# Expert phase of the fused block: deeper staging of early peer_v blocks, and the hand-over from the first 42 expert blocks to the next 32

A Trainium2 kernel in raw Bass, reviewed for correctness before it was run.

## The reference

~~~python
import math
import jax, jax.numpy as jnp
from jax import lax
import numpy as np
D_MODEL = 1024
BATCH = 1
SEQ = 256
DEPTH = 1
GRID_W = 64
WIN_H = 8
WIN_W = 16
NA_HEADS = 8
NA_HEAD_DIM = 64
NA_WIDTH = NA_HEADS * NA_HEAD_DIM
SG_GROUPS = 4
SG_GROUP_DIM = 128
SG_WIDTH = SG_GROUPS * SG_GROUP_DIM
SG_CHUNK = 128
IN_COLS = 3 * NA_WIDTH + 2 * SG_WIDTH + 2 * D_MODEL
PEER_HEADS = 8
PEER_N_KEYS = 128
PEER_N_EXPERTS = PEER_N_KEYS * PEER_N_KEYS
PEER_KEY_DIM = 256
PEER_HALF = PEER_KEY_DIM // 2
PEER_TOPK = 16
PEER_BLOCK = 128
DN_ALPHA = (2 * DEPTH) ** 0.25
DN_BETA = (8 * DEPTH) ** -0.25
LN_EPS = 1e-5
kernel_name = "hybrid_natten_sgu_peer_deepnorm"
def layer_norm(x, g, b):
    xf = x.astype(jnp.float32)
    mu = jnp.mean(xf, axis=-1, keepdims=True)
    xc = xf - mu
    var = jnp.mean(xc * xc, axis=-1, keepdims=True)
    y = xc * lax.rsqrt(var + LN_EPS)
    return (y * g.astype(jnp.float32) + b.astype(jnp.float32)).astype(x.dtype)
def neighbourhood_attention(q, k, v, rpb):
    b, s, h, dh = q.shape
    rows = s // GRID_W
    kh = min(WIN_H, rows)
    kw = WIN_W
    qg = q.reshape(b, rows, GRID_W, h, dh)
    kg = k.reshape(b, rows, GRID_W, h, dh)
    vg = v.reshape(b, rows, GRID_W, h, dh)
    cols = np.arange(GRID_W)
    col_start = np.clip(cols - kw // 2, 0, GRID_W - kw)
    col_idx = col_start[:, None] + np.arange(kw)[None, :]
    dc = col_idx - cols[:, None] + (WIN_W - 1)
    scale = dh ** -0.5
    def row_block(r):
        rs = jnp.clip(r - kh // 2, 0, rows - kh)
        q_r = lax.dynamic_index_in_dim(qg, r, axis=1, keepdims=False)
        k_r = lax.dynamic_slice_in_dim(kg, rs, kh, axis=1)[:, :, col_idx]
        v_r = lax.dynamic_slice_in_dim(vg, rs, kh, axis=1)[:, :, col_idx]
        dr = rs + jnp.arange(kh) - r + (WIN_H - 1)
        bias = rpb[:, dr[None, :, None], dc[:, None, :]]
        logits = jnp.einsum('bqhd,bkqwhd->bhqkw', q_r, k_r).astype(jnp.float32) * scale
        logits = logits + bias.astype(jnp.float32)[None]
        p = jax.nn.softmax(logits.reshape(b, h, GRID_W, kh * kw), axis=-1)
        p = p.reshape(b, h, GRID_W, kh, kw).astype(v.dtype)
        return jnp.einsum('bhqkw,bkqwhd->bqhd', p, v_r)
    out = lax.map(row_block, jnp.arange(rows))
    return out.transpose(1, 0, 2, 3, 4).reshape(b, s, h * dh)
def spatial_gating(u, v, norm_g, norm_b, w_s, b_s):
    b, s, _ = u.shape
    n = s // SG_CHUNK
    v = layer_norm(v, norm_g, norm_b)
    vc = v.reshape(b, n, SG_CHUNK, SG_GROUPS, SG_GROUP_DIM)
    mixed = jnp.einsum('gpq,bnqgc->bnpgc', w_s, vc) + b_s.T[None, None, :, :, None]
    return u * mixed.reshape(b, s, SG_WIDTH)
def peer_layer(x, wq, subkeys1, subkeys2, u_tab, v_tab):
    b, s, d = x.shape
    xb = x.reshape(b * s // PEER_BLOCK, PEER_BLOCK, d)
    def block(xt):
        q = (xt @ wq).reshape(PEER_BLOCK, PEER_HEADS, PEER_KEY_DIM)
        s1 = jnp.einsum('thd,nd->thn', q[..., :PEER_HALF], subkeys1).astype(jnp.float32)
        s2 = jnp.einsum('thd,nd->thn', q[..., PEER_HALF:], subkeys2).astype(jnp.float32)
        v1, i1 = lax.top_k(s1, PEER_TOPK)
        v2, i2 = lax.top_k(s2, PEER_TOPK)
        cand = (v1[..., :, None] + v2[..., None, :]).reshape(PEER_BLOCK, PEER_HEADS, PEER_TOPK * PEER_TOPK)
        vals, pos = lax.top_k(cand, PEER_TOPK)
        e1 = jnp.take_along_axis(i1, pos // PEER_TOPK, axis=-1)
        e2 = jnp.take_along_axis(i2, pos % PEER_TOPK, axis=-1)
        ids = e1 * PEER_N_KEYS + e2
        g = jax.nn.softmax(vals, axis=-1)
        a = jnp.einsum('td,thkd->thk', xt, u_tab[ids])
        hid = (jax.nn.gelu(a.astype(jnp.float32)) * g).astype(xt.dtype)
        return jnp.einsum('thk,thkd->td', hid, v_tab[ids])
    return lax.map(block, xb).reshape(b, s, d)
def setup_inputs(seed: int = 0) -> dict:
    key = jax.random.key(seed)
    ks = jax.random.split(key, 20)
    f32 = jnp.float32
    nrm = lambda k, shp, sc: jax.random.normal(k, shp, f32) * sc
    L = DEPTH
    return {
        "x": nrm(ks[0], (BATCH, SEQ, D_MODEL), 1.0),
        "w_in": nrm(ks[1], (L, D_MODEL, IN_COLS), D_MODEL ** -0.5),
        "na_rpb": nrm(ks[2], (L, NA_HEADS, 2 * WIN_H - 1, 2 * WIN_W - 1), 0.1),
        "sg_norm_g": 1.0 + nrm(ks[3], (L, SG_WIDTH), 0.02),
        "sg_norm_b": nrm(ks[4], (L, SG_WIDTH), 0.02),
        "sg_spatial_w": nrm(ks[5], (L, SG_GROUPS, SG_CHUNK, SG_CHUNK), SG_CHUNK ** -0.5),
        "sg_spatial_b": 1.0 + nrm(ks[6], (L, SG_GROUPS, SG_CHUNK), 0.02),
        "w_branch_na": nrm(ks[7], (L, NA_WIDTH, D_MODEL), NA_WIDTH ** -0.5),
        "w_branch_sg": nrm(ks[8], (L, SG_WIDTH, D_MODEL), SG_WIDTH ** -0.5),
        "w_out": nrm(ks[9], (L, D_MODEL, D_MODEL), DN_BETA * D_MODEL ** -0.5),
        "ln1_g": 1.0 + nrm(ks[10], (L, D_MODEL), 0.02),
        "ln1_b": nrm(ks[11], (L, D_MODEL), 0.02),
        "peer_wq": nrm(ks[12], (L, D_MODEL, PEER_HEADS * PEER_KEY_DIM), D_MODEL ** -0.5),
        "peer_subkeys1": nrm(ks[13], (L, PEER_N_KEYS, PEER_HALF), PEER_HALF ** -0.5),
        "peer_subkeys2": nrm(ks[14], (L, PEER_N_KEYS, PEER_HALF), PEER_HALF ** -0.5),
        "peer_u": nrm(ks[15], (L, PEER_N_EXPERTS, D_MODEL), D_MODEL ** -0.5),
        "peer_v": nrm(ks[16], (L, PEER_N_EXPERTS, D_MODEL), DN_BETA),
        "ln2_g": 1.0 + nrm(ks[17], (L, D_MODEL), 0.02),
        "ln2_b": nrm(ks[18], (L, D_MODEL), 0.02),
    }
def reference(x, w_in, na_rpb, sg_norm_g, sg_norm_b, sg_spatial_w, sg_spatial_b,
              w_branch_na, w_branch_sg, w_out, ln1_g, ln1_b, peer_wq, peer_subkeys1,
              peer_subkeys2, peer_u, peer_v, ln2_g, ln2_b):
    b, s, _ = x.shape
    splits = np.cumsum([NA_WIDTH, NA_WIDTH, NA_WIDTH, SG_WIDTH, SG_WIDTH, D_MODEL]).tolist()
    for l in range(DEPTH):
        proj = x @ w_in[l]
        q, k, v, su, sv, ga, gb = jnp.split(proj, splits, axis=-1)
        hd = (b, s, NA_HEADS, NA_HEAD_DIM)
        y_na = neighbourhood_attention(q.reshape(hd), k.reshape(hd), v.reshape(hd), na_rpb[l])
        y_sg = spatial_gating(jax.nn.gelu(su), jax.nn.gelu(sv), sg_norm_g[l], sg_norm_b[l],
                              sg_spatial_w[l], sg_spatial_b[l])
        merged = jax.nn.sigmoid(ga) * (y_na @ w_branch_na[l]) + jax.nn.sigmoid(gb) * (y_sg @ w_branch_sg[l])
        x = layer_norm(DN_ALPHA * x + merged @ w_out[l], ln1_g[l], ln1_b[l])
        y_peer = peer_layer(x, peer_wq[l], peer_subkeys1[l], peer_subkeys2[l], peer_u[l], peer_v[l])
        x = layer_norm(DN_ALPHA * x + y_peer, ln2_g[l], ln2_b[l])
    return x
_drawn_inputs = setup_inputs
def setup_inputs(seed=0):
    import zlib
    import numpy as np
    out = dict(_drawn_inputs(seed))
    spreads = {}
    factors = {'na_rpb': 2.869,
     'sg_norm_g': 3.716,
     'sg_norm_b': 3.712,
     'sg_spatial_b': 3.512,
     'ln2_g': 2.87,
     'ln2_b': 2.903}
    for name, (base, spread) in spreads.items():
        noise = np.random.default_rng([zlib.crc32(name.encode()), seed]).standard_normal(out[name].shape)
        drawn = base * np.exp(spread * noise) if base else spread * noise
        out[name] = __import__('jax').numpy.asarray(drawn.astype(out[name].dtype))
    for name, factor in factors.items():
        out[name] = (out[name] * factor).astype(out[name].dtype)
    return out
~~~

## The kernel before

This version passed the check below.

Parts that the change does not touch are left out, as marked.

~~~python
import math
import concourse.bass as bass
from concourse import mybir
F32 = mybir.dt.float32
F32R = mybir.dt.float32r
U32 = mybir.dt.uint32
ALU = mybir.AluOpType
ACT = mybir.ActivationFunctionType
AX_X = mybir.AxisListType.X
P = 128
D = 1024
T = 256
TB = T // P
KD = D // P
HEADS, DH = 8, 64
GRID_W, ROWS = 64, T // 64
WIN_H, WIN_W = 8, 16
RPB_W = 2 * WIN_W - 1
RPB_H = 2 * WIN_H - 1
W5 = 512
KW = W5 // P
GROUPS = 4
PH = 8
NK = 128
TOPK = 16
SLOTS = PH * TOPK
NEXP = NK * NK
ALPHA = 2.0 ** 0.25
EPS = 1e-5
LOWEST = -3.0e38
MASKED = -1.0e30
NB = NK
NPRE = 42
NDUR = 32
NEARLY = NPRE + NDUR
BODY = 8
PARTS = 4
PT = T // PARTS
PB = NDUR // PARTS
CHUNKS = ["q", "k", "v", "ga0", "ga1", "gb0", "gb1", "sv", "su", "na", "sg", "o0", "o1", "w0", "w1", "w2", "w3"]
COL0 = {"q": 0, "k": W5, "v": 2 * W5, "su": 3 * W5, "sv": 4 * W5,
        "ga0": 5 * W5, "ga1": 6 * W5, "gb0": 7 * W5, "gb1": 8 * W5}
NHC = 2 * len(CHUNKS)
JOBS = []
for _c, _n in enumerate(CHUNKS):
    if _n in ("na", "sg"):
        JOBS += [(_n + "0", [2 * _c]), (_n + "1", [2 * _c + 1])]
    else:
        JOBS.append((_n, [2 * _c, 2 * _c + 1]))
JOB = {n: j for j, (n, _) in enumerate(JOBS)}
JOB_OF_HC = {h: j for j, (_, hs) in enumerate(JOBS) for h in hs}
LAST_HC = {j: hs[-1] for j, (_, hs) in enumerate(JOBS)}
HC = {n: 2 * c for c, n in enumerate(CHUNKS)}
ATT0 = HC["ga0"]
PICKS_AT = {HC["w2"]: [0, 1], HC["w2"] + 1: [2, 3], HC["w3"]: [4, 5, 6], HC["w3"] + 1: [7, 8, 9]}
PICKED = 10
STEPS = 6 * PH - PICKED + 3 * 2 * TB
Q = 32
NQ = P // Q
def free(ap, *dims, start=0):
    return bass.AP(ap.tensor, ap.offset + start, [list(ap.ap[0]), *[list(d) for d in dims]])
def hybrid_block(nc, x, w_in, na_rpb, sg_norm_g, sg_norm_b, sg_spatial_w, sg_spatial_b, w_branch_na,
                 w_branch_sg, w_out, ln1_g, ln1_b, peer_wq, peer_subkeys1, peer_subkeys2, peer_u,
# ... lines 64 to 66 left out
    def sb(name, shape, at, dt=F32):
        return nc.alloc_sbuf_tensor_at(name, shape, dt, offset=base + int(at))
    ident = sb("ident", [P, P], 0)
    iota = sb("iota", [P, P], 512)
# ... lines 71 to 116 left out
    G = sb("G", [P, NK * T], 25 * K1)
# ... lines 118 to 129 left out
    uT3_lo = sb("uT3_lo", [P, KD, P], 165 * K1, F32R)
    v_hi = sb("v_hi", [P, 2, D], 185 * K1, F32R)
    v_lo = sb("v_lo", [P, 2, D], 193 * K1, F32R)
    act_e = sb("act_e", [P, 2, T], 201 * K1)
    hid_hi = sb("hid_hi", [P, 2, T], 203 * K1, F32R)
# ... lines 135 to 148 left out
    ps = nc.psum_tensor("ps", [P, 8, 512], F32).__enter__()
    def acc(j):
        return ps[:, 2 * (j % 2):2 * (j % 2) + 2, :].rearrange("p a b -> p (a b)")
    names = ["x_in", "rpb_in", "ws_in", "bs_in", "sgn_in", "ln1_in", "sk_in", "ln2_in",
             "w_in0", "w_in1", "w_hi_done", "w_lo_done", "w_used", "acc_free0", "acc_free1",
             "pool_done", "mask_done", "ident_ready", "tp_done", "tp_hi", "tp_lo", "tp_copied", "score_done", "logit_done",
             "max_done", "exp_done", "prob_ready", "probT_done", "probT_copied", "pv_done", "yna_hi_done",
             "yna_lo_done", "gelu_done", "mix_done", "sgln_done", "ysg_done", "ysgT_done", "ysgT_hi_done",
             "ysgT_lo_done", "merged_sum", "mrg_hi_done", "mrg_lo_done", "ln_var", "ln_std", "x1_ready",
             "act_hi_done", "act_lo_done", "key_scores", "sc_copied", "soft_in", "soft_exp", "route_done",
             "routeT_done", "routeT_copied", "onehots", "g_bank", "g_copied", "g_scaled", "settled_mult", "settled_copy",
             "u_in0", "u_in1", "v_in0", "v_in1", "u_read", "u_turned", "uT_hi_done", "uT_lo_done", "v_hi_done",
             "v_lo_done", "a_done", "act_done", "hid_done", "hid_m", "hid_h", "y_done", "z_done", "out_ready",
             "stored", "dve"]
    s = {n: nc.semaphore(n).__enter__() for n in names}
    class Chain:
        def __init__(self, eng, sem):
            self.eng, self.sem, self.n = eng, sem, 0
        def step(self, ins):
            ins.then_inc(self.sem, 1)
            self.n += 1
            return self.n
        def wait(self, n=None):
            self.eng.wait_ge(self.sem, self.n if n is None else n)
    u_dram = peer_u[0]
    v_dram = peer_v[0]
    def chunk_source(n):
        if n in COL0:
            return w_in[0, :, COL0[n]:COL0[n] + W5].rearrange("(p k) n -> p k n", p=P)
        if n in ("na", "sg"):
            w = w_branch_na if n == "na" else w_branch_sg
            return w[0].rearrange("(k p) n -> p k n", p=P)
        c = int(n[1]) * W5
        if n[0] == "w":
            return peer_wq[0, :, c:c + W5].rearrange("(p k) n -> p k n", p=P)
        return w_out[0, :, c:c + W5].rearrange("(k p) n -> p k n", p=P)
    def half_source(hc):
        c = hc // 2
        raw = w_raw[:, c % 2, :]
        if CHUNKS[c] in ("na", "sg"):
            return raw.rearrange("p (k n) -> p k n", k=KW)[:, :, (hc % 2) * W5:(hc % 2 + 1) * W5]
        return raw.rearrange("p (k n) -> p k n", k=KD)[:, (hc % 2) * KW:(hc % 2 + 1) * KW, :]
    blocks = nc.Block()
    block = blocks.__enter__()
    @block.sync
    def _(sp):
        sp.dma_start(xres[:], x[0].rearrange("(b p) d -> p b d", p=P)).then_inc(s["x_in"], 16)
        for c, n in enumerate(CHUNKS):
            if c >= 2:
                sp.wait_ge(s["w_lo_done"], 2 * (c - 1))
            dst = w_raw[:, c % 2, :].rearrange("p (k n) -> p k n", k=KW if n in ("na", "sg") else KD)
            sp.dma_start(dst, chunk_source(n)).then_inc(s[f"w_in{c % 2}"], 16)
            if c == 0:
# ... lines 202 to 204 left out
            if c == 1:
                for h in range(HEADS):
                    for r in range(ROWS):
                        at = (h * RPB_H + WIN_H - ROWS + r) * RPB_W + WIN_W - GRID_W
                        src = bass.AP(na_rpb.tensor, na_rpb.offset + at,
                                      [[1, GRID_W], [RPB_W, ROWS], [1, GRID_W]])
                        b, p0 = r // 2, GRID_W * (r % 2)
# ... lines 212 to 219 left out
        def load_u(b, slot):
            sp.dma_start(u_raw[:, slot, :], u_dram[bass.ds(b * P, P), :]).then_inc(s[f"u_in{slot}"], 16)
        def load_u_squares(b, slot):
            rows = u_dram[bass.ds(b * P, P), :].rearrange("(c i) (a m) -> a i c m", c=NQ, a=NQ)
            for a in range(NQ):
                sp.dma_start(u_raw[a * Q:(a + 1) * Q, slot, :].rearrange("p (c m) -> p c m", c=NQ), rows[a]) \
                    .then_inc(s[f"u_in{slot}"], 16)
        def load_v(b, slot):
            sp.dma_start(v_raw[:, slot, :], v_dram[bass.ds(b * P, P), :]).then_inc(s[f"v_in{slot}"], 16)
        sp.wait_ge(s["mrg_lo_done"], 2)
        for slot in range(2):
            load_u(NB - NPRE + slot, slot)
        with sp.Fori(1, NPRE // 2) as i:
            for slot in range(2):
                sp.wait_ge(s["u_read"], 2 * i + slot - 1)
                load_u(2 * i + (NB - NPRE + slot), slot)
        sp.wait_ge(s["a_done"], NPRE)
        for slot in range(2):
            load_v(NB - NPRE + slot, slot)
        for part in range(PARTS):
            with sp.Fori(0, PB // 2) as i:
                for slot in range(2):
                    sp.wait_ge(s["u_read"], 2 * i + (NPRE + PB * part + slot - 1))
                    load_u(2 * i + (NB - NPRE - PB * (part + 1) + slot), slot)
        sp.wait_ge(s["u_read"], NEARLY - 1)
        load_u(0, 0)
        sp.wait_ge(s["u_read"], NEARLY)
        load_u_squares(1, 1)
        with sp.Fori(1, NPRE // 2) as i:
            for slot in range(2):
                sp.wait_ge(s["v_lo_done"], 4 * i + (2 * slot - 2))
                load_v(2 * i + (NB - NPRE + slot), slot)
        with sp.Fori(0, NDUR // 2) as i:
            for slot in range(2):
                sp.wait_ge(s["v_lo_done"], 4 * i + (2 * NPRE + 2 * slot - 2))
                load_v(2 * i + (NB - NEARLY + slot), slot)
        for slot in range(2):
            if slot == 0:
                sp.wait_ge(s["u_read"], NEARLY + 1)
            else:
                sp.wait_ge(s["u_turned"], 1)
            load_u_squares(2 + slot, slot)
            sp.wait_ge(s["v_lo_done"], 2 * (NEARLY + slot - 1))
            load_v(slot, slot)
        with sp.Fori(1, (NB - NEARLY) // 2 - 1) as i:
            for slot in range(2):
                sp.wait_ge(s["u_turned"], 2 * i + slot)
                load_u_squares(2 * i + (2 + slot), slot)
                sp.wait_ge(s["v_lo_done"], 4 * i + 2 * (NEARLY + slot - 1))
                load_v(2 * i + slot, slot)
        for slot in range(2):
            sp.wait_ge(s["v_lo_done"], 2 * (NB + slot - 3))
            load_v(NB - NEARLY - 2 + slot, slot)
        sp.wait_ge(s["hid_h"], NB)
        sp.dma_start(ln2g[:], ln2_g[0:1, :].broadcast_to([P, D])).then_inc(s["ln2_in"], 16)
        sp.dma_start(ln2b[:], ln2_b[0:1, :].broadcast_to([P, D])).then_inc(s["ln2_in"], 16)
# ... lines 276 to 311 left out
    def _(act):
# ... lines 313 to 372 left out
        for hc in range(NHC + 2):
# ... lines 374 to 379 left out
            for j in range(len(JOBS)):
                if LAST_HC[j] == hc - 1 and not JOBS[j][0].startswith(("na", "sg", "o")):
                    evacuate(j)
            h = hc - ATT0 - 1
            if 0 <= h < HEADS:
                attention_exp(h)
            if 0 <= h - 2 < HEADS:
                copy_probT(h - 2)
            if h - 4 >= 1 and (h - 4) % 2 == 1 and h - 4 < HEADS:
                yna_split((h - 4) // 2)
            if hc == HC["sv"] + 2:
# ... lines 391 to 399 left out
            if hc == HC["w0"]:
                sqrt_var(1, TB)
                split_act(1, 6)
            if HC["w0"] + 3 <= hc and (hc - HC["w0"] - 3) % 2 == 0 and (hc - HC["w0"] - 3) // 2 < 4:
                copy_scores((hc - HC["w0"] - 3) // 2)
        def round_uT(n, banks, dst):
            act.wait_ge(s["u_read"], n + 1)
            act.activation(dst.rearrange("p a b -> p (a b)"), ps[:, banks:banks + 2, :].rearrange("p a b -> p (a b)"),
                           ACT.Copy).then_inc(s["uT_hi_done"], 1)
        def pre_slot(k):
            return uT3_hi[:] if k % 3 == 2 else uT_hi[:, k % 3]
        def pre_six(i, last):
            for k in range(6):
                if not (last and k >= 4):
                    round_uT(6 * i + k + 2, 6 - 4 * (k % 2), pre_slot(k + 2))
                act.wait_ge(s["a_done"], 6 * i + k + 1)
                act.activation(G[:, bass.ds((6 * i + (NB - NPRE + k)) * T, T)], ps[:, k % 2, 0:T],
                               ACT.Gelu_apprx_tanh).then_inc(s["act_done"], 1)
        round_uT(0, 6, pre_slot(0))
        round_uT(1, 2, pre_slot(1))
        with act.Fori(0, NPRE // 6 - 1) as i:
            pre_six(i, False)
        act.wait_ge(s["soft_in"], 1)
        act.activation(gw[:].rearrange("p a b -> p (a b)"), gw[:].rearrange("p a b -> p (a b)"), ACT.Exp) \
            .then_inc(s["soft_exp"], 1)
        pre_six(NPRE // 6 - 1, True)
        round_uT(NPRE, 6, uT_hi[:, 0])
        act.wait_ge(s["routeT_done"], 1)
        for n, dst in enumerate((e1T, e2T, gT)):
            act.activation(dst[:], ps[:, 2 + n // 2, (n % 2) * T:(n % 2 + 1) * T], ACT.Copy) \
                .then_inc(s["routeT_copied"], 1)
        G3 = G[:].rearrange("p (e t) -> p e t", t=T)
        def during(part, i, slot):
            h = PB * part + 2 * i + slot
            n = NPRE + h
            todo = NB - NPRE - PB * part
            round_uT(n + 1, 6, uT_hi[:, 1 - slot])
            act.wait_ge(s["a_done"], n + 1)
            act.activation(early[:].rearrange("p a b -> p (a b)")[:, bass.ds((2 * i + slot) * T, T)],
                           ps[:, 4 + slot, 0:T], ACT.Gelu_apprx_tanh).then_inc(s["act_done"], 1)
            for q in range(2):
                act.wait_ge(s["g_bank"], 2 * h + q + 1)
                act.activation(G3[:, 0:todo, bass.ds(8 * h + 4 * q, 4)],
                               ps[:, 2 * slot + q, :].rearrange("p (t e) -> p e t", t=4)[:, 0:todo, :], ACT.Copy) \
                    .then_inc(s["g_copied"], 1)
        for part in range(PARTS):
            if part:
                act.wait_ge(s["settled_mult"], part)
            with act.Fori(0, PB // 2) as i:
                for slot in range(2):
                    during(part, i, slot)
            top = NB - NPRE - PB * part
            if part < PARTS - 1:
                act.wait_ge(s["act_done"], NPRE + PB * (part + 1))
                act.activation(G3[:, top - PB:top, PT * (part + 1):T], early[:, :, PT * (part + 1):T], ACT.Copy) \
                    .then_inc(s["settled_copy"], 1)
                act.wait_ge(s["settled_copy"], part + 1)
        def round_v(slot, landed):
            act.wait_ge(s[f"v_in{slot}"], landed)
            for d in range(2):
                act.activation(v_hi[:, slot, d * 512:(d + 1) * 512], v_raw[:, slot, d * 512:(d + 1) * 512],
                               ACT.Copy).then_inc(s["v_hi_done"], 1)
        def round_turned(n, slot):
            act.wait_ge(s["u_turned"], n - NEARLY)
            act.activation(uT_hi[:, slot].rearrange("p a b -> p (a b)"),
                           uT_raw[:, slot].rearrange("p a b -> p (a b)"), ACT.Copy).then_inc(s["uT_hi_done"], 1)
        for slot in range(2):
            act.wait_ge(s["settled_mult"], PARTS + slot)
            round_v(slot, 16)
        round_turned(NEARLY + 1, 1)
        with act.Fori(0, (NEARLY - 2) // BODY) as i:
            for k in range(BODY):
                act.wait_ge(s["y_done"], BODY * i + (k + 1))
                round_v(k % 2, 8 * BODY * i + (16 * (k // 2) + 32))
        act.wait_ge(s["y_done"], NEARLY - 1)
        round_v(0, 16 * (NEARLY // 2) + 16)
        def pair(i, head, tail):
            for slot in range(2):
                n = 2 * i + slot
                act.wait_ge(s["a_done"], n + 1)
                if not head:
                    act.wait_ge(s["hid_done"], n - 1)
                act.activation(act_e[:, slot, :], ps[:, 4 + slot, 0:T], ACT.Gelu_apprx_tanh) \
                    .then_inc(s["act_done"], 1)
                if not tail:
                    round_turned(n + 2, slot)
                if tail and slot == 1:
                    continue
                act.wait_ge(s["y_done"], n)
                round_v(1 - slot, 16 * i + 16 if slot == 0 else 16 * i + 32)
        pair(NEARLY // 2, True, False)
        with act.Fori(NEARLY // 2 + 1, NB // 2 - 1) as i:
            pair(i, False, False)
        pair(NB // 2 - 1, False, True)
        sqrt_var(2, TB)
    @block.vector
    def _(dve):
        ch = Chain(dve, s["dve"])
        def split_act(first_tp, first_hi):
# ... lines 499 to 503 left out
        def layer_norm(n, src, width, g, b, dst, done, gb_in, blocks=TB):
            parts = width // 512
            ch.wait()
            for t in range(blocks):
                for q in range(parts):
                    ch.step(dve.bn_stats(stats[:, 12 * t + 6 * q:12 * t + 6 * q + 6],
                                         src[:, t, 512 * q:512 * q + 512]))
            for t in range(blocks):
# ... lines 512 to 514 left out
            dve.wait_ge(s["ln_std"], n + 1)
            ch.step(dve.reciprocal(rstd[:, 0:2], rstd[:, 0:2]))
            ch.wait()
            dve.wait_ge(gb_in, 32)
            for t in range(blocks):
                ch.step(dve.tensor_scalar(dst[:, t, :], src[:, t, :], mv[:, 2 * t:2 * t + 1],
                                          rstd[:, t:t + 1], ALU.subtract, ALU.mult))
                ch.wait()
# ... lines 523 to 592 left out
        def top16(vals, idx, src, spare):
            ch.step(dve.max(vals[:, 0:8], src))
            ch.wait()
            ch.step(dve.max_index(idx[:, 0:8], vals[:, 0:8], src))
            ch.step(dve.match_replace(spare, vals[:, 0:8], src, LOWEST))
            ch.wait()
            ch.step(dve.max(vals[:, 8:16], spare))
            ch.wait()
            ch.step(dve.max_index(idx[:, 8:16], vals[:, 8:16], spare))
        def pick(n):
            h, t, f = n // 6, n // 3 % TB, n % 3
            dve.wait_ge(s["sc_copied"], h // 2 + 1)
            if f < 2:
                top16(topv[:, t, h, f, :], topi[:, t, h, f, :], sc[:, h, t, f, :], sc2[:])
            else:
                ch.wait()
                c = cand[:, t, :]
                a = free(topv[:, t, h, 0, :], (1, TOPK), (0, TOPK))
                b = free(topv[:, t, h, 1, :], (0, TOPK), (1, TOPK))
                ch.step(dve.tensor_tensor(c.rearrange("p (a b) -> p a b", a=TOPK), a, b, ALU.add))
                ch.wait()
                top16(cv[:, t, h, :], cpos[:, t, h, :], c, cand2[:])
        def pre_slots(k):
            return (uT3_hi[:], uT3_lo[:]) if k % 3 == 2 else (uT_hi[:, k % 3], uT_lo[:, k % 3])
        def rest_uT(n, banks, hi, lo):
            dve.wait_ge(s["uT_hi_done"], n + 1)
            dve.tensor_tensor(lo.rearrange("p a b -> p (a b)"), ps[:, banks:banks + 2, :].rearrange("p a b -> p (a b)"),
                              hi.rearrange("p a b -> p (a b)").bitcast(F32), ALU.subtract) \
                .then_inc(s["uT_lo_done"], 1)
        def pre_split(step):
            for n in range(step * NPRE // STEPS, (step + 1) * NPRE // STEPS):
                rest_uT(n, 6 - 4 * (n % 2), *pre_slots(n))
        for hc in range(NHC + 2):
            if hc < NHC:
                dve.wait_ge(s["w_hi_done"], hc + 1)
                dve.tensor_tensor(w_lo[:, hc % 2], half_source(hc), w_hi[:, hc % 2].bitcast(F32),
                                  ALU.subtract).then_inc(s["w_lo_done"], 1)
            for j in range(len(JOBS)):
                if LAST_HC[j] == hc - 1:
                    if JOBS[j][0].startswith(("na", "sg")):
# ... lines 633 to 638 left out
            if 0 <= h - 1 < HEADS:
                normalise(h - 1)
            if h - 4 >= 1 and (h - 4) % 2 == 1 and h - 4 < HEADS:
                yna_split((h - 4) // 2)
            if hc == HC["sv"] + 2:
# ... lines 644 to 665 left out
        flat = cpos[:].rearrange("p t h k -> p (t h k)")
        ch.step(dve.tensor_scalar(chalf[:, 0].rearrange("p t h k -> p (t h k)"), flat, 4, None,
                                  ALU.logical_shift_right))
        ch.step(dve.tensor_scalar(chalf[:, 1].rearrange("p t h k -> p (t h k)"), flat, TOPK - 1, None,
                                  ALU.bitwise_and))
        ch.step(dve.tensor_copy(topf[:].rearrange("p t h f k -> p (t h f k)"),
                                topi[:].rearrange("p t h f k -> p (t h f k)")))
        ch.wait()
        ch.step(dve.tensor_copy(chalff[:].rearrange("p f t h k -> p (f t h k)"),
                                chalf[:].rearrange("p f t h k -> p (f t h k)")))
        ch.wait()
        step = 6 * PH - PICKED
        for t in range(TB):
            for f, dst in enumerate((e1f, e2f)):
                e = eq[:].rearrange("p (h j) a -> p h j a", h=PH)
                rank = free(chalff[:, f, t, 0, :], (1, SLOTS), (0, TOPK))
                ch.wait()
                ch.step(dve.tensor_tensor(eq[:], rank, free(iota[:, 0:1], (0, SLOTS), (1, TOPK)), ALU.is_equal))
                keys = free(topf[:, t, 0, f, :], (2 * TOPK, PH), (0, TOPK), (1, TOPK))
                pre_split(step)
                ch.wait()
                ch.step(dve.tensor_tensor(e, e, keys, ALU.mult))
                pre_split(step + 1)
                ch.wait()
                ch.step(dve.tensor_reduce(dst[:, t, :], eq[:], AX_X, ALU.add))
                pre_split(step + 2)
                step += 3
        rest_uT(NPRE, 6, uT_hi[:, 0], uT_lo[:, 0])
        dve.wait_ge(s["soft_exp"], 1)
        ch.step(dve.tensor_reduce(gsum, gwr, AX_X, ALU.add))
        ch.wait()
        ch.step(dve.reciprocal(ginv, gsum))
        ch.wait()
        dve.tensor_tensor(gwr, gwr, free(ginv, (1, TB * PH), (0, TOPK)), ALU.mult) \
            .then_inc(s["route_done"], 1)
        dve.wait_ge(s["routeT_copied"], 3)
        G3 = G[:].rearrange("p (e t) -> p e t", t=T)
        def scale_four(group, bank, part):
            dve.wait_ge(s["g_copied"], group + 1)
            first = NB - NPRE - PB * part
            cells = G3[:, first:NB, bass.ds(4 * group, 4)]
            dve.tensor_tensor(cells, ps[:, bank, :].rearrange("p (t e) -> p e t", t=4)[:, first:NB, :], cells,
                              ALU.mult).then_inc(s["g_scaled"], 1)
        def onehots_four(group, q, first):
            if not first:
                dve.wait_ge(s["g_bank"], group - 1)
            dve.tensor_tensor(onehot2[:, 4 * q:4 * q + 4, :], free(iota[:, 0:1], (0, 4), (1, NK)),
                              e2T[:, bass.ds(4 * group, 4)].unsqueeze(2).broadcast_to([P, 4, NK]), ALU.is_equal)
            for k in range(4):
                ins = dve.tensor_scalar(onehot1g[:, 4 * q + k, :], iota[:], e1T[:, bass.ds(4 * group + k, 1)],
                                        gT[:, bass.ds(4 * group + k, 1)], ALU.is_equal, ALU.mult)
            ins.then_inc(s["onehots"], 1)
        def settle(part, b0, blocks):
            first = NB - NPRE - PB * (part + 1) + b0
            cells = G3[:, first:first + blocks, 0:PT * (part + 1)]
            dve.tensor_tensor(cells, cells, early[:, b0:b0 + blocks, 0:PT * (part + 1)], ALU.mult) \
                .then_inc(s["settled_mult"], 1)
        def during(part, i, slot, head):
            h = PB * part + 2 * i + slot
            begins = isinstance(i, int) and slot == 0
            for q in range(2):
                onehots_four(2 * h + q, q, head)
            if begins and part:
                dve.wait_ge(s["act_done"], NPRE + PB * part)
                dve.wait_ge(s["g_copied"], 2 * PB * part)
                settle(part - 1, 0, PB)
            rest_uT(NPRE + h + 1, 6, uT_hi[:, 1 - slot], uT_lo[:, 1 - slot])
            for q in range(2):
                if not head:
                    scale_four(2 * h + q - 2, 2 * (1 - slot) + q, part - 1 if begins else part)
            if begins and part:
                dve.wait_ge(s["settled_mult"], part)
                dve.wait_ge(s["settled_copy"], part)
        for part in range(PARTS):
            for slot in range(2):
                during(part, 0, slot, part == 0 and slot == 0)
            with dve.Fori(1, PB // 2) as i:
                for slot in range(2):
                    during(part, i, slot, False)
        for q in range(2):
            scale_four(T // 4 - 2 + q, 2 + q, PARTS - 1)
        def rest_v(n, slot):
            for d in range(2):
                dve.wait_ge(s["v_hi_done"], 2 * n + d + 1)
                dve.tensor_tensor(v_lo[:, slot, d * 512:(d + 1) * 512], v_raw[:, slot, d * 512:(d + 1) * 512],
                                  v_hi[:, slot, d * 512:(d + 1) * 512].bitcast(F32),
                                  ALU.subtract).then_inc(s["v_lo_done"], 1)
        def split_hidden(n, slot, hidden, head):
            if not head:
                dve.wait_ge(s["y_done"], n - 1)
            dve.tensor_copy(hid_hi[:, slot, :], hidden).then_inc(s["hid_h"], 1)
            dve.wait_ge(s["hid_h"], n + 1)
            dve.tensor_tensor(hid_lo[:, slot, :], hidden, hid_hi[:, slot, :].bitcast(F32),
                              ALU.subtract).then_inc(s["hid_done"], 1)
        def turn(landed, slot):
            dve.wait_ge(s[f"u_in{slot}"], landed)
            dve.transpose(uT_raw[:, slot].rearrange("p k (c i) -> p c k i", c=NQ),
                          u_raw[:, slot, :].rearrange("p (c j k) -> p c k j", c=NQ, k=KD)).then_inc(s["u_turned"], 1)
        def rest_turned(n, slot):
            dve.wait_ge(s["uT_hi_done"], n + 1)
            dve.tensor_tensor(uT_lo[:, slot].rearrange("p a b -> p (a b)"),
                              uT_raw[:, slot].rearrange("p a b -> p (a b)"),
                              uT_hi[:, slot].rearrange("p a b -> p (a b)").bitcast(F32), ALU.subtract) \
                .then_inc(s["uT_lo_done"], 1)
        dve.wait_ge(s["g_scaled"], T // 4)
        for slot in range(2):
            split_hidden(slot, slot, G[:, (NB - NPRE + slot) * T:(NB - NPRE + slot + 1) * T], True)
        dve.wait_ge(s["act_done"], NEARLY)
        for half in range(2):
            settle(PARTS - 1, half * (PB // 2), PB // 2)
        for slot in range(2):
            rest_v(slot, slot)
        turn(16 * (NEARLY // 2 + NQ), 1)
        with dve.Fori(0, (NPRE - 2) // BODY) as i:
            for k in range(BODY):
                split_hidden(BODY * i + (2 + k), k % 2, G[:, bass.ds((BODY * i + (NB - NPRE + 2 + k)) * T, T)], False)
                rest_v(BODY * i + (2 + k), k % 2)
        rest_turned(NEARLY + 1, 1)
        dve.wait_ge(s["settled_mult"], PARTS + 1)
        with dve.Fori(0, NDUR // BODY) as i:
            for k in range(BODY):
                split_hidden(BODY * i + (NPRE + k), k % 2, G[:, bass.ds((BODY * i + (NB - NEARLY + k)) * T, T)], False)
                rest_v(BODY * i + (NPRE + k), k % 2)
        def pair(j, tail):
            for slot in range(2):
                n = 2 * j + (NEARLY + slot)
                dve.wait_ge(s["act_done"], n + 1)
                dve.tensor_tensor(act_e[:, slot, :], act_e[:, slot, :], G[:, bass.ds((2 * j + slot) * T, T)], ALU.mult) \
                    .then_inc(s["hid_m"], 1)
                dve.wait_ge(s["hid_m"], n - NEARLY + 1)
                split_hidden(n, slot, act_e[:, slot, :], False)
                if not tail:
                    before = NEARLY // 2 + (1 if slot == 0 else 0)
                    turn(16 * NQ * j + (16 * before + 16 * NQ * (1 + slot)), slot)
                rest_v(n, slot)
                if not tail:
                    rest_turned(n + 2, slot)
        with dve.Fori(0, (NB - NEARLY) // 2 - 1) as j:
            pair(j, False)
        pair((NB - NEARLY) // 2 - 1, True)
        dve.wait_ge(s["y_done"], NB)
        for t in range(TB):
            ch.step(dve.scalar_tensor_tensor(xres[:, t, :], xres[:, t, :], ALPHA,
                                             ps[:, 2 * t:2 * t + 2, :].rearrange("p a b -> p (a b)"),
                                             ALU.mult, ALU.add))
        layer_norm(2, xres, D, ln2g, ln2b, xres, s["out_ready"], s["ln2_in"])
    @block.tensor
    def _(pe):
        pe.wait_ge(s["ident_ready"], 3)
        def columns(ap, k):
            return ap.rearrange("p (c k) -> p c k", k=KD)[:, :, k]
        def transpose_rows(ready, wait_free):
            for t, g in ((t, g) for g in range(4) for t in range(TB)):
# ... lines 819 to 900 left out
        for hc in range(NHC + 2):
# ... lines 902 to 956 left out
            if hc == HC["o1"] + 1:
# ... lines 958 to 962 left out
                transpose_rows((s["x1_ready"], TB), free_bank)
            if hc >= HC["w0"] + 2 and (hc - HC["w0"] - 2) % 2 == 0 and (hc - HC["w0"] - 2) // 2 < 4:
                key_scores((hc - HC["w0"] - 2) // 2)
        def transpose_u(landed, slot, banks):
            pe.wait_ge(s[f"u_in{slot}"], landed)
            for k in range(KD):
                ins = pe.transpose(ps[:, banks + k // 4, (k % 4) * P:(k % 4 + 1) * P],
                                   columns(u_raw[:, slot, :], k), ident[:])
            ins.then_inc(s["u_read"], 1)
        def expert_inputs(hi, lo, bank):
            for k in range(KD):
                for part in range(3):
                    ins = pe.matmul(ps[:, bank, 0:T], (hi, hi, lo)[part][:, k, :],
                                    (act_hi, act_lo, act_hi)[part][:, k, :],
                                    start=(k == 0 and part == 0), stop=(k == KD - 1 and part == 2))
            ins.then_inc(s["a_done"], 1)
        def pre_slots(k):
            return (uT3_hi[:], uT3_lo[:]) if k % 3 == 2 else (uT_hi[:, k % 3], uT_lo[:, k % 3])
        def pre_six(i, head, last):
            for k in range(6):
                n = 6 * i + k
                pe.wait_ge(s["uT_lo_done"], n + 1)
                if not (last and k >= 4):
                    transpose_u(48 * i + 16 * ((k + 2) // 2 + 1), k % 2, 6 - 4 * (k % 2))
                if not (head and k < 2):
                    pe.wait_ge(s["act_done"], n - 1)
                expert_inputs(*pre_slots(k), k % 2)
        pe.wait_ge(s["sc_copied"], 4)
        transpose_u(16, 0, 6)
        transpose_u(16, 1, 2)
        pre_six(0, True, False)
        with pe.Fori(1, NPRE // 6 - 1) as i:
            pre_six(i, False, False)
        pre_six(NPRE // 6 - 1, False, True)
        transpose_u(8 * NPRE + 16, 0, 6)
        pe.wait_ge(s["uT_lo_done"], NPRE + 1)
        transpose_u(8 * NPRE + 16, 1, 6)
        expert_inputs(uT_hi[:, 0], uT_lo[:, 0], 4)
        pe.wait_ge(s["route_done"], 1)
        for n, src in enumerate((e1f, e2f, gw)):
            for t in range(TB):
                ins = pe.transpose(ps[:, 2 + n // 2, (n % 2) * T + t * P:(n % 2) * T + (t + 1) * P], src[:, t, :], ident[:])
        ins.then_inc(s["routeT_done"], 1)
        def during(part, i, slot, head):
            h = PB * part + 2 * i + slot
            n = NPRE + h
            if not (head and slot == 0):
                pe.wait_ge(s["uT_lo_done"], n + 1)
                transpose_u(8 * (NPRE + PB * part) + 16 * i + 16 + 16 * slot, 1 - slot, 6)
                pe.wait_ge(s["act_done"], n - 1)
                expert_inputs(uT_hi[:, slot], uT_lo[:, slot], 4 + slot)
            for q in range(2):
                pe.wait_ge(s["onehots"], 2 * h + q + 1)
                if not head:
                    pe.wait_ge(s["g_copied"], 2 * h + q - 3)
                    pe.wait_ge(s["g_scaled"], 2 * h + q - 3)
# ... lines 1019 to 1031 left out
        def expert_outputs(slot, opens, closes):
# ... lines 1033 to 1040 left out
            ins.then_inc(s["y_done"], 1)
        pe.wait_ge(s["uT_lo_done"], NEARLY + 1)
        pe.wait_ge(s["act_done"], NEARLY - 1)
        expert_inputs(uT_hi[:, 0], uT_lo[:, 0], 4)
        pe.wait_ge(s["g_copied"], T // 4)
        pe.wait_ge(s["g_scaled"], T // 4)
        def outputs_of(n, slot, opens, closes):
            pe.wait_ge(s["hid_done"], n + 1)
            pe.wait_ge(s["v_lo_done"], 2 * n + 2)
            expert_outputs(slot, opens, closes)
        outputs_of(0, 0, True, False)
# ... lines 1052 to 1055 left out
        def pair(i, head):
            for slot in range(2):
                n = 2 * i + slot
                if not (head and slot == 0):
                    pe.wait_ge(s["uT_lo_done"], n + 1)
                    pe.wait_ge(s["act_done"], n - 1)
                    expert_inputs(uT_hi[:, slot], uT_lo[:, slot], 4 + slot)
# ... lines 1063 to 1069 left out
_INS = ["x", "w_in", "na_rpb", "sg_norm_g", "sg_norm_b", "sg_spatial_w", "sg_spatial_b", "w_branch_na",
        "w_branch_sg", "w_out", "ln1_g", "ln1_b", "peer_wq", "peer_subkeys1", "peer_subkeys2", "peer_u",
        "peer_v", "ln2_g", "ln2_b"]
_OUTS = [((1, T, D), "float32")]
def kernel(**inputs):
# ... lines 1075 to 1080 left out
    for name in _INS:
# ... lines 1082 to 1086 left out
        args.append(nc.dram_tensor(f"in_{name}_dram", a.shape, _mybir.dt.from_np(a.dtype), kind="ExternalInput").ap())
    for i, (shape, dtype) in enumerate(_OUTS):
        dt = _mybir.dt.from_np(_np.dtype(dtype))
        args.append(nc.dram_tensor(f"out_{i}_dram", shape, dt, kind="ExternalOutput").ap())
# ... lines 1091 to 1095 left out
~~~

## The change

The early expert-output phase is bounded by how soon each peer_v block arrives, so its staging grows from two places to four by borrowing both halves of `u_raw` once the early peer_u blocks are consumed. Two new semaphores, `v_in2` and `v_in3`, track the borrowed places, and the later landing counts are rebased on `V_BEFORE`. The transpose and hi/lo split of block 42 also move into the last `pre_six` and the `pre_split` schedule, so the pipeline does not drain between the two phases.

~~~diff
--- before.py
+++ after.py
@@ -32,8 +32,9 @@
 NB = NK
 NPRE = 42
 NDUR = 32
 NEARLY = NPRE + NDUR
+V_BEFORE = 16 * -(-NEARLY // 4)
 BODY = 8
 PARTS = 4
 PT = T // PARTS
 PB = NDUR // PARTS
@@ -156,9 +157,9 @@
              "yna_lo_done", "gelu_done", "mix_done", "sgln_done", "ysg_done", "ysgT_done", "ysgT_hi_done",
              "ysgT_lo_done", "merged_sum", "mrg_hi_done", "mrg_lo_done", "ln_var", "ln_std", "x1_ready",
              "act_hi_done", "act_lo_done", "key_scores", "sc_copied", "soft_in", "soft_exp", "route_done",
              "routeT_done", "routeT_copied", "onehots", "g_bank", "g_copied", "g_scaled", "settled_mult", "settled_copy",
-             "u_in0", "u_in1", "v_in0", "v_in1", "u_read", "u_turned", "uT_hi_done", "uT_lo_done", "v_hi_done",
+             "u_in0", "u_in1", "v_in0", "v_in1", "v_in2", "v_in3", "u_read", "u_turned", "uT_hi_done", "uT_lo_done", "v_hi_done",
              "v_lo_done", "a_done", "act_done", "hid_done", "hid_m", "hid_h", "y_done", "z_done", "out_ready",
              "stored", "dve"]
     s = {n: nc.semaphore(n).__enter__() for n in names}
     class Chain:
@@ -181,8 +182,10 @@
         c = int(n[1]) * W5
         if n[0] == "w":
             return peer_wq[0, :, c:c + W5].rearrange("(p k) n -> p k n", p=P)
         return w_out[0, :, c:c + W5].rearrange("(k p) n -> p k n", p=P)
+    def v_slot(m):
+        return v_raw[:, m % 4, :] if m % 4 < 2 else u_raw[:, m % 4 - 2, :]
     def half_source(hc):
         c = hc // 2
         raw = w_raw[:, c % 2, :]
         if CHUNKS[c] in ("na", "sg"):
@@ -244,22 +247,29 @@
         sp.wait_ge(s["u_read"], NEARLY - 1)
         load_u(0, 0)
         sp.wait_ge(s["u_read"], NEARLY)
         load_u_squares(1, 1)
-        with sp.Fori(1, NPRE // 2) as i:
-            for slot in range(2):
-                sp.wait_ge(s["v_lo_done"], 4 * i + (2 * slot - 2))
-                load_v(2 * i + (NB - NPRE + slot), slot)
-        with sp.Fori(0, NDUR // 2) as i:
-            for slot in range(2):
-                sp.wait_ge(s["v_lo_done"], 4 * i + (2 * NPRE + 2 * slot - 2))
-                load_v(2 * i + (NB - NEARLY + slot), slot)
+        def load_early_v(b, k):
+            sp.dma_start(v_slot(k), v_dram[bass.ds(b * P, P), :]).then_inc(s[f"v_in{k % 4}"], 16)
+        sp.wait_ge(s["u_read"], NEARLY + 1)
+        load_early_v(NB - NPRE + 2, 2)
+        sp.wait_ge(s["u_turned"], 1)
+        load_early_v(NB - NPRE + 3, 3)
+        for m in range(4, 6):
+            sp.wait_ge(s["v_lo_done"], 2 * (m - 3))
+            load_early_v(NB - NPRE + m, m)
+        with sp.Fori(0, (NPRE - 6) // 4) as i:
+            for k in range(4):
+                sp.wait_ge(s["v_lo_done"], 8 * i + 2 * (3 + k))
+                load_early_v(4 * i + (NB - NPRE + 6 + k), 6 + k)
+        with sp.Fori(0, NDUR // 4) as i:
+            for k in range(4):
+                sp.wait_ge(s["v_lo_done"], 8 * i + 2 * (NPRE - 3 + k))
+                load_early_v(4 * i + (NB - NEARLY + k), NPRE + k)
         for slot in range(2):
-            if slot == 0:
-                sp.wait_ge(s["u_read"], NEARLY + 1)
-            else:
-                sp.wait_ge(s["u_turned"], 1)
+            sp.wait_ge(s["v_lo_done"], 2 * (NEARLY - 3 + slot))
             load_u_squares(2 + slot, slot)
+        for slot in range(2):
             sp.wait_ge(s["v_lo_done"], 2 * (NEARLY + slot - 1))
             load_v(slot, slot)
         with sp.Fori(1, (NB - NEARLY) // 2 - 1) as i:
             for slot in range(2):
@@ -409,9 +419,9 @@
         def pre_slot(k):
             return uT3_hi[:] if k % 3 == 2 else uT_hi[:, k % 3]
         def pre_six(i, last):
             for k in range(6):
-                if not (last and k >= 4):
+                if not (last and k == 5):
                     round_uT(6 * i + k + 2, 6 - 4 * (k % 2), pre_slot(k + 2))
                 act.wait_ge(s["a_done"], 6 * i + k + 1)
                 act.activation(G[:, bass.ds((6 * i + (NB - NPRE + k)) * T, T)], ps[:, k % 2, 0:T],
                                ACT.Gelu_apprx_tanh).then_inc(s["act_done"], 1)
@@ -422,9 +432,8 @@
         act.wait_ge(s["soft_in"], 1)
         act.activation(gw[:].rearrange("p a b -> p (a b)"), gw[:].rearrange("p a b -> p (a b)"), ACT.Exp) \
             .then_inc(s["soft_exp"], 1)
         pre_six(NPRE // 6 - 1, True)
-        round_uT(NPRE, 6, uT_hi[:, 0])
         act.wait_ge(s["routeT_done"], 1)
         for n, dst in enumerate((e1T, e2T, gT)):
             act.activation(dst[:], ps[:, 2 + n // 2, (n % 2) * T:(n % 2 + 1) * T], ACT.Copy) \
                 .then_inc(s["routeT_copied"], 1)
@@ -453,27 +462,27 @@
                 act.wait_ge(s["act_done"], NPRE + PB * (part + 1))
                 act.activation(G3[:, top - PB:top, PT * (part + 1):T], early[:, :, PT * (part + 1):T], ACT.Copy) \
                     .then_inc(s["settled_copy"], 1)
                 act.wait_ge(s["settled_copy"], part + 1)
-        def round_v(slot, landed):
-            act.wait_ge(s[f"v_in{slot}"], landed)
+        def round_v(slot, landed, place):
+            act.wait_ge(s[f"v_in{place % 4}"], landed)
             for d in range(2):
-                act.activation(v_hi[:, slot, d * 512:(d + 1) * 512], v_raw[:, slot, d * 512:(d + 1) * 512],
+                act.activation(v_hi[:, slot, d * 512:(d + 1) * 512], v_slot(place)[:, d * 512:(d + 1) * 512],
                                ACT.Copy).then_inc(s["v_hi_done"], 1)
         def round_turned(n, slot):
             act.wait_ge(s["u_turned"], n - NEARLY)
             act.activation(uT_hi[:, slot].rearrange("p a b -> p (a b)"),
                            uT_raw[:, slot].rearrange("p a b -> p (a b)"), ACT.Copy).then_inc(s["uT_hi_done"], 1)
         for slot in range(2):
             act.wait_ge(s["settled_mult"], PARTS + slot)
-            round_v(slot, 16)
+            round_v(slot, 16, slot)
         round_turned(NEARLY + 1, 1)
         with act.Fori(0, (NEARLY - 2) // BODY) as i:
             for k in range(BODY):
                 act.wait_ge(s["y_done"], BODY * i + (k + 1))
-                round_v(k % 2, 8 * BODY * i + (16 * (k // 2) + 32))
+                round_v(k % 2, 4 * BODY * i + 16 * ((2 + k) // 4 + 1), 2 + k)
         act.wait_ge(s["y_done"], NEARLY - 1)
-        round_v(0, 16 * (NEARLY // 2) + 16)
+        round_v(0, V_BEFORE + 16, 0)
         def pair(i, head, tail):
             for slot in range(2):
                 n = 2 * i + slot
                 act.wait_ge(s["a_done"], n + 1)
@@ -485,9 +494,9 @@
                     round_turned(n + 2, slot)
                 if tail and slot == 1:
                     continue
                 act.wait_ge(s["y_done"], n)
-                round_v(1 - slot, 16 * i + 16 if slot == 0 else 16 * i + 32)
+                round_v(1 - slot, 16 * i + (V_BEFORE - 8 * NEARLY + 16 * (1 + slot)), 1 - slot)
         pair(NEARLY // 2, True, False)
         with act.Fori(NEARLY // 2 + 1, NB // 2 - 1) as i:
             pair(i, False, False)
         pair(NB // 2 - 1, False, True)
@@ -619,9 +628,9 @@
             dve.tensor_tensor(lo.rearrange("p a b -> p (a b)"), ps[:, banks:banks + 2, :].rearrange("p a b -> p (a b)"),
                               hi.rearrange("p a b -> p (a b)").bitcast(F32), ALU.subtract) \
                 .then_inc(s["uT_lo_done"], 1)
         def pre_split(step):
-            for n in range(step * NPRE // STEPS, (step + 1) * NPRE // STEPS):
+            for n in range(step * (NPRE + 1) // STEPS, (step + 1) * (NPRE + 1) // STEPS):
                 rest_uT(n, 6 - 4 * (n % 2), *pre_slots(n))
         for hc in range(NHC + 2):
             if hc < NHC:
                 dve.wait_ge(s["w_hi_done"], hc + 1)
@@ -689,9 +698,8 @@
                 ch.wait()
                 ch.step(dve.tensor_reduce(dst[:, t, :], eq[:], AX_X, ALU.add))
                 pre_split(step + 2)
                 step += 3
-        rest_uT(NPRE, 6, uT_hi[:, 0], uT_lo[:, 0])
         dve.wait_ge(s["soft_exp"], 1)
         ch.step(dve.tensor_reduce(gsum, gwr, AX_X, ALU.add))
         ch.wait()
         ch.step(dve.reciprocal(ginv, gsum))
@@ -743,12 +751,12 @@
                 for slot in range(2):
                     during(part, i, slot, False)
         for q in range(2):
             scale_four(T // 4 - 2 + q, 2 + q, PARTS - 1)
-        def rest_v(n, slot):
+        def rest_v(n, slot, place):
             for d in range(2):
                 dve.wait_ge(s["v_hi_done"], 2 * n + d + 1)
-                dve.tensor_tensor(v_lo[:, slot, d * 512:(d + 1) * 512], v_raw[:, slot, d * 512:(d + 1) * 512],
+                dve.tensor_tensor(v_lo[:, slot, d * 512:(d + 1) * 512], v_slot(place)[:, d * 512:(d + 1) * 512],
                                   v_hi[:, slot, d * 512:(d + 1) * 512].bitcast(F32),
                                   ALU.subtract).then_inc(s["v_lo_done"], 1)
         def split_hidden(n, slot, hidden, head):
             if not head:
@@ -773,20 +781,20 @@
         dve.wait_ge(s["act_done"], NEARLY)
         for half in range(2):
             settle(PARTS - 1, half * (PB // 2), PB // 2)
         for slot in range(2):
-            rest_v(slot, slot)
+            rest_v(slot, slot, slot)
         turn(16 * (NEARLY // 2 + NQ), 1)
         with dve.Fori(0, (NPRE - 2) // BODY) as i:
             for k in range(BODY):
                 split_hidden(BODY * i + (2 + k), k % 2, G[:, bass.ds((BODY * i + (NB - NPRE + 2 + k)) * T, T)], False)
-                rest_v(BODY * i + (2 + k), k % 2)
+                rest_v(BODY * i + (2 + k), k % 2, 2 + k)
         rest_turned(NEARLY + 1, 1)
         dve.wait_ge(s["settled_mult"], PARTS + 1)
         with dve.Fori(0, NDUR // BODY) as i:
             for k in range(BODY):
                 split_hidden(BODY * i + (NPRE + k), k % 2, G[:, bass.ds((BODY * i + (NB - NEARLY + k)) * T, T)], False)
-                rest_v(BODY * i + (NPRE + k), k % 2)
+                rest_v(BODY * i + (NPRE + k), k % 2, NPRE + k)
         def pair(j, tail):
             for slot in range(2):
                 n = 2 * j + (NEARLY + slot)
                 dve.wait_ge(s["act_done"], n + 1)
@@ -796,9 +804,9 @@
                 split_hidden(n, slot, act_e[:, slot, :], False)
                 if not tail:
                     before = NEARLY // 2 + (1 if slot == 0 else 0)
                     turn(16 * NQ * j + (16 * before + 16 * NQ * (1 + slot)), slot)
-                rest_v(n, slot)
+                rest_v(n, slot, slot)
                 if not tail:
                     rest_turned(n + 2, slot)
         with dve.Fori(0, (NB - NEARLY) // 2 - 1) as j:
             pair(j, False)
@@ -981,9 +989,9 @@
         def pre_six(i, head, last):
             for k in range(6):
                 n = 6 * i + k
                 pe.wait_ge(s["uT_lo_done"], n + 1)
-                if not (last and k >= 4):
+                if not (last and k == 5):
                     transpose_u(48 * i + 16 * ((k + 2) // 2 + 1), k % 2, 6 - 4 * (k % 2))
                 if not (head and k < 2):
                     pe.wait_ge(s["act_done"], n - 1)
                 expert_inputs(*pre_slots(k), k % 2)
@@ -993,9 +1001,8 @@
         pre_six(0, True, False)
         with pe.Fori(1, NPRE // 6 - 1) as i:
             pre_six(i, False, False)
         pre_six(NPRE // 6 - 1, False, True)
-        transpose_u(8 * NPRE + 16, 0, 6)
         pe.wait_ge(s["uT_lo_done"], NPRE + 1)
         transpose_u(8 * NPRE + 16, 1, 6)
         expert_inputs(uT_hi[:, 0], uT_lo[:, 0], 4)
         pe.wait_ge(s["route_done"], 1)
~~~

## The check

The check is the build for the chip, then a run in the instruction-level simulator with its race detector on. The run must end, and the outputs must be finite and agree with the reference within bounds. The ways it can end:

A. it passes
B. a data race: two accesses to the same memory (SBUF, PSUM or DRAM) that nothing orders, a PSUM bank conflict among them
C. a semaphore race: a wait that different increments can meet, or an increment or clear that is not ordered with a wait and can change what the wait sees
D. deadlock or hang: instructions wait on each other for ever, whether the build finds the cycle, the simulator stops, or the run times out
E. NaN or inf turns up in an output or on the way
F. wrong values: finite, but they differ from the reference by more than the check allows
G. a read of memory that was never written or still holds another tile's data, or an access out of bounds
H. the build refuses the kernel: no space, an operand or instruction that the hardware rules do not allow, or a check of the builder such as low-precision accumulation
I. the chip stops the program with an error

## The review, before the run

**Hand-over at block 42 (highest risk).** In the last `pre_six` (i = 6), PE now runs `transpose_u(48 * i + 16 * ((k + 2) // 2 + 1), k % 2, ...)` at k = 4. That means `pe.wait_ge(s["u_in0"], 352)`, the 22nd load of slot 0. It comes before `expert_inputs` of blocks 40 and 41 in PE's program order.

SP's side is unchanged. Two prologue loads and `sp.Fori(1, NPRE // 2)` give slot 0 1 + 20 = 21 loads, so `u_in0` = 336. SP then executes `sp.wait_ge(s["a_done"], NPRE)`, which needs 42. The 22nd slot-0 load is the first `load_u` of the `for part in range(PARTS)` loop, after that wait.

`a_done` rises by one at the end of each `expert_inputs`. When PE reaches n = 40 it has finished blocks 0..39, so `a_done` is 40. PE waits for `u_in0` ≥ 352, which only SP's next load can supply. SP waits for `a_done` ≥ 42, which only PE's next two `expert_inputs` can supply. Neither can move.

In the old code `not (last and k >= 4)` skipped this transpose. Blocks 40 and 41 were computed first, SP was released, and `transpose_u(8 * NPRE + 16, 0, 6)` followed. The count 352 is the same in both versions; only its place relative to `a_done` changed. No other shown code raises `u_in0` before the SP wait, and the old counts agree with 21 loads there.

The other engines join the stall. ACT stops in `round_uT(42, ...)` on `u_read` ≥ 43, and DVE stops in `rest_uT(42, ...)` on `uT_hi_done` ≥ 43.

**Rest of the move.**
- Block 42 keeps banks 6 and 7 and `uT_hi[:, 0]`. PE's wait `uT_lo_done` ≥ 41 frees the banks after block 40's split. ACT's earlier `a_done` ≥ 40 frees the slot after block 39.
- `pre_split` over 50 steps now covers n = 0..42 exactly once. After the 38 pick steps it has reached 32 blocks, so the `soft_in` wait gains no new cycle.

**Four v places, WAR.**
- Place 2 (`u_raw[:, 0]`) is loaded after `u_read` ≥ 75, when block 0's transpose is done. Place 3 is loaded after `u_turned` ≥ 1.
- Block m ≥ 4 waits for `v_lo_done` ≥ 2(m−3), which is `rest_v(m−4)` complete. This holds in the m = 4, 5 lines, in the nine trips from m = 6 and in the eight trips from m = 42. DVE's split follows ACT's rounding of the same block, so both readers are covered.
- The square loads wait for 142 and 144, so blocks 70 and 71 have left places 2 and 3. The next `load_v` pair waits for 146 and 148, covering blocks 72 and 73.

**Landing counts.**
- Early `round_v` needs 32i + 16((2+k)//4 + 1). Block 2 gives 16 on `v_in2` and block 4 gives 32 on `v_in0`, both right.
- Places 0 and 1 each take 19 early blocks, matching `V_BEFORE` = 304. Block 74 needs 320 on `v_in0`, block 75 needs 320 on `v_in1` and block 76 needs 336 on `v_in0`; all match.
- `u_in` counts are unaffected, because borrowed loads signal `v_in2` and `v_in3`.
- Each v place has its own semaphore with one load in flight, so no partial count can satisfy a wait.

**Shapes and numerics.** `v_slot` returns a 1024-column fp32 row block in either buffer. The hi/lo arithmetic is unchanged. The v staging is sound on paper, but execution stops before its steady state.

Least trusted place: the k = 4 transpose in the last `pre_six`, against SP's `a_done` wait.

Chances: A 2%, B 1%, C 1%, D 94%, E 0.5%, F 0.5%, G 0.5%, H 0.5%, I 0%.

Forecast: D.

## The result

The version deadlocked.

~~~text
DeadlockException: Deadlock detected!
simulate(): machine quiescent with 58 timeline(s) still parked — deadlock:
  core 0 I-230: parked on SemWait { wait: SyncWait { sync_type: semaphore, id: 172, ant_name: Some("a_done"), wait_mode: sem_ge_imm, wait_value: Some(42), wait_reg: None }, receive_overhead_ns: 0 }
  core 0 I-2365: parked on SemWait { wait: SyncWait { sync_type: semaphore, id: 168, ant_name: Some("uT_hi_done"), wait_mode: sem_ge_imm, wait_value: Some(43), wait_reg: None }, receive_overhead_ns: 7 }
  core 0 I-2367: parked on DeviceAcquire { device: Engine { engine: DVE, component: WAIT_STAGE }, role: OTHER, parts: DeviceParts { mask: 65535, mode: 0 } }
  core 0 I-2369: parked on DeviceAcquire { device: Engine { engine: DVE, component: WAIT_STAGE }, role: OTHER, parts: DeviceParts { mask: 65535, mode: 0 } }
  core 0 I-2371: parked on DeviceAcquire { device: Engine { engine: DVE, component: WAIT_STAGE }, role: OTHER, parts: DeviceParts { mask: 65535, mode: 0 } }
  core 0 I-2373: parked on DeviceAcquire { device: Engine { engine: DVE, component: WAIT_STAGE }, role: OTHER, parts: DeviceParts { mask: 65535, mode: 0 } }
  core 0 I-2374: parked on DeviceAcquire { device: Engine { engine: DVE, component: WAIT_STAGE }, role: OTHER, parts: DeviceParts { mask: 65535, mode: 0 } }
  core 0 I-2375: parked on DeviceAcquire { device: Engine { engine: DVE, component: WAIT_STAGE }, role: OTHER, parts: DeviceParts { mask: 65535, mode: 0 } }
  core 0 I-2376: parked on DeviceAcquire { device: Engine { engine: DVE, component: WAIT_STAGE }, role: OTHER, parts: DeviceParts { mask: 65535, mode: 0 } }
  core 0 I-2377: parked on DeviceAcquire { device: Engine { engine: DVE, component: WAIT_STAGE }, role: OTHER, parts: DeviceParts { mask: 65535, mode: 0 } }
  core 0 I-2381: parked on DeviceAcquire { device: Engine { engine: DVE, component: ISSUE_QUEUE }, role: OTHER, parts: DeviceParts { mask: 65535, mode: 0 } }
  core 0 I-6340: parked on DeviceAcquire { device: Engine { engine: PE, component: WAIT_STAGE }, role: OTHER, parts: DeviceParts { mask: 65535, mode: 0 } }
  core 0 I-6340: parked on SemWait { wait: SyncWait { sync_type: semaphore, id: 160, ant_name: Some("u_in0"), wait_mode: sem_ge_imm, wait_value: Some(352), wait_reg: None }, receive_overhead_ns: 29 }
  core 0 I-6341: parked on DeviceAcquire { device: Engine { engine: PE, component: WAIT_STAGE }, role: OTHER, parts: DeviceParts { mask: 65535, mode: 0 } }
  core 0 I-6342: parked on DeviceAcquire { device: Engine { engine: PE, component: WAIT_S
~~~

## The repair

A later version passed the same check. Against the failing version:

~~~diff
--- before.py
+++ after.py
@@ -230,23 +230,26 @@
         def load_v(b, slot):
             sp.dma_start(v_raw[:, slot, :], v_dram[bass.ds(b * P, P), :]).then_inc(s[f"v_in{slot}"], 16)
         sp.wait_ge(s["mrg_lo_done"], 2)
         for slot in range(2):
             load_u(NB - NPRE + slot, slot)
         with sp.Fori(1, NPRE // 2) as i:
             for slot in range(2):
                 sp.wait_ge(s["u_read"], 2 * i + slot - 1)
                 load_u(2 * i + (NB - NPRE + slot), slot)
+        for slot in range(2):
+            sp.wait_ge(s["u_read"], NPRE + slot - 1)
+            load_u(NB - NPRE - PB + slot, slot)
         sp.wait_ge(s["a_done"], NPRE)
         for slot in range(2):
             load_v(NB - NPRE + slot, slot)
         for part in range(PARTS):
-            with sp.Fori(0, PB // 2) as i:
+            with sp.Fori(0 if part else 1, PB // 2) as i:
                 for slot in range(2):
                     sp.wait_ge(s["u_read"], 2 * i + (NPRE + PB * part + slot - 1))
                     load_u(2 * i + (NB - NPRE - PB * (part + 1) + slot), slot)
         sp.wait_ge(s["u_read"], NEARLY - 1)
         load_u(0, 0)
         sp.wait_ge(s["u_read"], NEARLY)
         load_u_squares(1, 1)
         def load_early_v(b, k):
             sp.dma_start(v_slot(k), v_dram[bass.ds(b * P, P), :]).then_inc(s[f"v_in{k % 4}"], 16)
~~~

## Which parts matter

Each of these was run through the same check:

- only the part of the repair at lines 239 to 239 (from `sp.wait_ge(s["a_done"], NPRE)`) of the failing version: failed with a data race ("RaceCondition: Single-core race (core 0) / WRITE(u_raw_104) without proper synchronization with prior op READ(u_raw_104) which is PE instruction #2895, but this WRITE is only synchronized with PE instructions through #2894. The current op is SDMA packets on HWDGE queue of SP (qSPDynamicHW) engines 0,1,2,3,4,5,6,7,8,9,10,11,12,13,14,15 (#105 on engine 0). / Prior Instruction I-6405 :  PE Matmult wait:S[u_in1]>=352 out=[dt.float32@ps_set+3072:[[4096, 128], [1, 128]]] in=[dt.float32@ident_49_set:[[128, 128], [1, 128]], dt.float32@u_raw_104_set+1024:[[2048, ")
- only the part of the repair at lines 243 to 243 (from `with sp.Fori(0, PB // 2) as i:`) of the failing version: deadlocked, as before

## Why

**The fault.** The change lets PE transpose block 42 inside the last `pre_six`: `if not (last and k == 5):` replaces `if not (last and k >= 4):`. SP's load order was not moved to match.

PE order in that last call (i = 6):
- At k = 2 and k = 3, PE transposes blocks 40 and 41, so `u_read` reaches 42.
- At k = 4, `transpose_u(48 * i + 16 * ((k + 2) // 2 + 1), k % 2, ...)` waits for `u_in0` ≥ 288 + 16 · 4 = 352.
- Only after that, in the same trip, does PE run `expert_inputs` of block 40. Block 41 follows at k = 5. So `a_done` stands at 40 when PE waits.

SP order:
- One slot-0 load comes before `sp.Fori(1, NPRE // 2)` and 20 inside it. That is 21 loads, so `u_in0` = 336.
- `sp.wait_ge(s["a_done"], NPRE)` follows and needs 42.
- The 22nd slot-0 load is in the first trip of the `PB // 2` loop of part 0, behind that wait.

PE needs a load that SP issues only after `a_done` ≥ 42. SP needs two increments that PE makes only after the transpose. The tool names both ends: `a_done` at 42, and `u_in0` at 352. It also shows a wait for `uT_hi_done` at 43, which matches DVE's `rest_uT(42, ...)`, a consequence of the missing transpose. The printed message is cut off, so ACT's wait is not seen.

In the earlier version the same count of 352 was harmless. `transpose_u(8 * NPRE + 16, 0, 6)` stood after the whole last `pre_six`, when `a_done` was on its way to 42 without it.

**The repair.** It issues the 22nd load of each slot before SP's `a_done` wait, each behind `sp.wait_ge(s["u_read"], NPRE + slot - 1)`. These waits are for 41 and 42, that is, for the transposes of blocks 40 and 41, the last readers of slots 0 and 1. PE makes both before its wait at k = 4, so the cycle is gone and each slot is still free before it is overwritten. This is a cure.

The second hunk, `Fori(0 if part else 1, PB // 2)`, drops the trip that would load the same two blocks again.

**What the part runs decide.** Both hunks are needed.
- Changing only the loop start deadlocked as before, because the load PE waits for was still not issued ahead of SP's `a_done` wait.
- Adding only the early loads removed that deadlock but failed with a race on `u_raw`. The prior read waits on `u_in1` ≥ 352 at offset 1024, which fits the slot-1 transpose of block 43, `transpose_u(8 * NPRE + 16, 1, 6)`. The leftover trip 0 waits only for `u_read` ≥ 42, which says nothing about block 43. It therefore reloads slot 1 while PE may be reading it.
- The tool says the write is ordered only up to the PE instruction just before that read. This fits SP's `a_done` ≥ 42, met by the end of block 41's `expert_inputs`. Trip 1's slot-1 load waits for `u_read` ≥ 44, which covers block 43's transpose, so the write is read here as trip 0; the message itself does not name the trip.
- The duplicate would also have left every later `u_in` count one load ahead of its wait. That effect was not reached.

**Not involved.** The four v places, `V_BEFORE`, the `v_in2` and `v_in3` counts, the wider `pre_split` and ACT's rounding of block 42 stay as they were in the version that passed.

**Not settled.** Undoing only the block-42 move and keeping the v staging should also end the deadlock; not run. Why SP waits for `a_done` before loading `v_raw` cannot be read from the shown lines, since the address of `v_raw` is left out.

## On a chip

It would hang on a chip as well: the two waits are real semaphore waits, and neither engine can reach the instruction that satisfies the other. This rests on the program order in the code and on the Trainium skill's page "Debugging Trainium Hangs", which lists unsatisfiable semaphore waits among the causes of kernel hangs; no chip run is shown.

## The review in hindsight

The review named the cause and the letter. The deciding step was to check the moved wait against the engine that feeds it: "PE waits for `u_in0` ≥ 352, which only SP's next load can supply. SP waits for `a_done` ≥ 42, which only PE's next two `expert_inputs` can supply." It counted 21 slot-0 loads before SP's wait and placed the transpose ahead of blocks 40 and 41. The tool later printed 352 and 42 for these waits, and 43 for DVE's.

It also noted that the count itself had not changed, "only its place relative to `a_done` changed", which is why checking wait values alone would not have found the fault. Its finding that the v staging was sound is borne out by the passing version, which keeps it.

## What to carry to other kernels

When a wait moves earlier in one engine's program, find the instruction that satisfies it and every wait that stands before that instruction on its own engine. A threshold that is still correct can deadlock if the feeding engine first waits for work that now comes after the moved wait. When a load is hoisted as the remedy, remove it from the loop it came from: here the leftover duplicate had a guard that was already met, and it raced with the reader of the hoisted load.
